# A change to a kernel

A Trainium2 kernel in raw Bass. Each change is traced through the code before it is run; then its result is given, and at the end why.

## The inputs

From the reference program:

~~~python
D_MODEL = 1024
BATCH = 1
SEQ = 4096
DEPTH = 1
DEC_BATCH = 8
DEC_SEQ = 4
PAST_LEN = 4096
PAGE_SIZE = 128
D_ATTN = D_MODEL // 2
D_RNN = D_MODEL // 2
D_MIX = D_ATTN + D_RNN
HEAD_DIM = 64
N_HEADS = D_ATTN // HEAD_DIM
N_KV_HEADS = 2
N_IDX_HEADS = 8
IDX_HEAD_DIM = 32
TOPK_MAX = 256
Q_BLOCK = 128
ROPE_THETA = 10000.0
CONV_WIDTH = 4
RG_BLOCKS = 8
RG_BLOCK_W = D_RNN // RG_BLOCKS
RG_C = 8.0
N_GROUPS = 4
EXPERTS_PER_GROUP = 8
N_EXPERTS = N_GROUPS * EXPERTS_PER_GROUP
TOP_K_IN_GROUP = 2
D_EXPERT = 256
MOE_BLOCK = 128
NORM_EPS = 1e-6
D_Q = N_HEADS * HEAD_DIM
D_KV = N_KV_HEADS * HEAD_DIM
D_IQ = N_IDX_HEADS * IDX_HEAD_DIM
SPLITS = (D_Q, D_KV, D_KV, D_IQ, IDX_HEAD_DIM, N_IDX_HEADS, D_RNN, D_RNN)
D_IN = D_Q + 2 * D_KV + D_IQ + IDX_HEAD_DIM + N_IDX_HEADS + 2 * D_RNN
kernel_name = 'hymba_dsa_rglru_hmoe_step'
~~~

The reference program's inputs, by name, type and shape:

~~~text
x_prompt: float32 [1, 4096, 1024]
x_sample: float32 [8, 4, 1024]
cache_k: float32 [1, 320, 128, 2, 64]
cache_v: float32 [1, 320, 128, 2, 64]
cache_idx_k: float32 [1, 320, 128, 32]
state_conv: float32 [1, 8, 3, 512]
state_rglru: float32 [1, 8, 512]
page_table: int32 [8, 32]
c_prompt: float32 [1, 1024]
c_sample: float32 [8, 1024]
ada_w: float32 [1, 1024, 6144]
ada_b: float32 [1, 6144]
norm1_g: float32 [1, 1024]
w_in: float32 [1, 1024, 2088]
conv_w: float32 [1, 4, 512]
conv_b: float32 [1, 512]
rg_wa: float32 [1, 8, 64, 64]
rg_ba: float32 [1, 512]
rg_wx: float32 [1, 8, 64, 64]
rg_bx: float32 [1, 512]
rg_lambda: float32 [1, 512]
attn_out_g: float32 [1, 512]
rnn_out_g: float32 [1, 512]
w_out: float32 [1, 1024, 1024]
norm2_g: float32 [1, 1024]
router_grp_w: float32 [1, 1024, 4]
router_grp_b: float32 [1, 4]
router_exp_w: float32 [1, 1024, 32]
router_exp_b: float32 [1, 32]
exp_w_gate: float32 [1, 32, 1024, 256]
exp_w_up: float32 [1, 32, 1024, 256]
exp_w_down: float32 [1, 32, 256, 1024]
final_g: float32 [1024]
~~~

## The kernel

This version passes the check below. Parts that the changes do not touch are left out, as marked.

~~~python
import math
from contextlib import ExitStack, contextmanager
import numpy as np
import concourse.bass as bass
from concourse import mybir
F32 = mybir.dt.float32
BF16 = mybir.dt.bfloat16
I32 = mybir.dt.int32
U32 = mybir.dt.uint32
ALU = mybir.AluOpType
ACT = mybir.ActivationFunctionType
AX = mybir.AxisListType
ds = bass.ds
P = 128
D = 1024
DC = D // P
SEQ = 4096
PT = SEQ // P
T = PT + 1
NS, DECQ = 8, 4
SR = NS * DECQ
# ... lines 22 to 27 left out
D_IN = 2088
# ... lines 29 to 32 left out
PAST = 4096
NEG = -3.0e38
DROP = -1.0e30
CUT = 512
# ... lines 37 to 44 left out
def phase_semaphore(nc, name):
    sem = nc.alloc_semaphore(name)
    yield sem
    nc.clear_and_free_semaphores([sem])
@contextmanager
def phase_end(nc):
    yield
    nc.all_engine_barrier()
# ... lines 53 to 55 left out
    def link(self, ins):
        self.n += 1
        ins.then_inc(self.sem, 1)
        self.e.wait_ge(self.sem, self.n)
# ... lines 60 to 68 left out
def rms_scale(v, ch, out, ssq, width, k):
    at = 1 if width == D else 2
    ch.link(v.tensor_tensor(out, ssq, k[:, at:at + 1], ALU.mult))
    ch.link(v.tensor_tensor(out, out, k[:, 3:4], ALU.add))
    return v.tensor_tensor(out, out, k[:, 0:1], ALU.pow)
def phase_ada(nc, A, S):
    with ExitStack() as ctx:
        ctx.enter_context(phase_end(nc))
        sb = lambda n, s, d=F32: ctx.enter_context(nc.sbuf_tensor(n, s, d))
        pb = lambda n, s: ctx.enter_context(nc.psum_tensor(n, s, F32))
        R = 1 + NS
        c = sb("ada_c", [R, D]); sg = sb("ada_sg", [R, D]); sc = sb("ada_sc", [R, D])
        cT = sb("ada_cT", [P, DC, R])
        w = sb("ada_w_sb", [P, 2, DC, CUT])
        mod = sb("ada_mod", [R, 6 * D]); bias = sb("ada_bias", [R, 6 * D])
        gain = sb("ada_gain", [R, 2, D])
        zero = sb("ada_zero", [P, D])
        pT = pb("ada_pT", [P, DC, 16]); pm = pb("ada_pm", [P, 2, CUT])
        s = {n: ctx.enter_context(phase_semaphore(nc, "ada_" + n)) for n in
             ("c_loaded", "sig", "silu", "transposed", "cT", "product", "summed", "gains", "zeroed", "stored", "own")}
        w_loaded = [ctx.enter_context(phase_semaphore(nc, f"ada_w_loaded{k}")) for k in range(2)]
        NW = 6 * D // CUT
        wv = A["ada_w"][0].rearrange("(c p) n -> p c n", p=P)
        with nc.Block() as block:
            @block.sync
            def _(e):
                e.dma_start(c[0:1, :], A["c_prompt"]).then_inc(s["c_loaded"], 16)
                e.dma_start(c[1:R, :], A["c_sample"]).then_inc(s["c_loaded"], 16)
# ... lines 97 to 102 stand in the diff
                e.dma_start(S["xs"][SR:P, :], zero[SR:P, :]).then_inc(s["stored"], 16)
                e.dma_start(S["attn"][PT * P + SR:NTOK, :], zero[0:P - SR, 0:RN]).then_inc(s["stored"], 16)
                e.dma_start(S["xs"][0:SR, :], A["x_sample"].rearrange("n t d -> (n t) d")).then_inc(s["stored"], 16)
                for k in range(RC):
                    e.dma_start(S["rnnT"][k, :, SEQ + SR:NTOK], zero[:, 0:P - SR]).then_inc(s["stored"], 16)
                e.wait_ge(s["stored"], 16 * (4 + RC))
            @block.gpsimd
            def _(e):
                e.memset(zero[:, :], 0.0).then_inc(s["zeroed"], 1)
            @block.scalar
            def _(e):
                e.dma_start(bias[:, :], A["ada_b"].partition_broadcast(R) if False else A["ada_b"][0:1, :].to_broadcast([R, 6 * D])).then_inc(s["c_loaded"], 16)
                e.dma_start(gain[:, 0, :], A["norm1_g"][0:1, :].to_broadcast([R, D])).then_inc(s["c_loaded"], 16)
                e.dma_start(gain[:, 1, :], A["norm2_g"][0:1, :].to_broadcast([R, D])).then_inc(s["c_loaded"], 16)
                e.wait_ge(s["c_loaded"], 80)
                e.activation(sg[:, :], c[:, :], ACT.Sigmoid).then_inc(s["sig"], 1)
            @block.vector
            def _(e):
                ch = Chain(e, s["own"])
                e.wait_ge(s["sig"], 1)
                e.wait_ge(s["c_loaded"], 80)
                e.tensor_tensor(sc[:, :], c[:, :], sg[:, :], ALU.mult).then_inc(s["silu"], 1)
                e.wait_ge(s["transposed"], 1)
                e.tensor_copy(cT[:, :, :], pT[:, :, 0:R]).then_inc(s["cT"], 1)
                for n in range(NW):
                    e.wait_ge(s["product"], n + 1)
                    at = slice(n * CUT, (n + 1) * CUT)
                    e.tensor_tensor(mod[:, at], pm[0:R, n % 2, :], bias[:, at], ALU.add).then_inc(s["summed"], 1)
                e.wait_ge(s["summed"], NW)
                for k, at in enumerate((1, 4)):
                    m = mod[:, at * D:(at + 1) * D]
                    e.scalar_tensor_tensor(m, m, 1.0, gain[:, k, :], ALU.add, ALU.mult).then_inc(s["gains"], 1)
            @block.tensor
            def _(e):
                e.wait_ge(s["silu"], 1)
                for k in range(DC):
                    last = e.transpose(pT[:, k, 0:R], sc[:, k * P:(k + 1) * P], S["ident"][0:R, 0:R])
                last.then_inc(s["transposed"], 1)
                e.wait_ge(s["cT"], 1)
                for n in range(NW):
                    e.wait_ge(w_loaded[n % 2], 16 * (n // 2 + 1))
                    wait(e, s["summed"], n - 1)
                    for k in range(DC):
                        last = e.matmul(pm[0:R, n % 2, :], cT[:, k, :], w[:, n % 2, k, :], start=k == 0, stop=k == DC - 1)
                    last.then_inc(s["product"], 1)
def load_mods(e, S, sem, pr, sa, which):
    n = 0
    for k, m in enumerate(which):
        at = slice(m * D, (m + 1) * D)
        e.dma_start(pr[:, k, :], S["mod"][0:1, at].to_broadcast([P, D])).then_inc(sem, 16)
        n += 1
        for q in range(NS):
            e.dma_start(sa[DECQ * q:DECQ * (q + 1), k, :],
                        S["mod"][1 + q:2 + q, at].to_broadcast([DECQ, D])).then_inc(sem, 16)
            n += 1
    return n
def phase_project(nc, A, S):
    with ExitStack() as ctx:
# ... lines 161 to 167 stand in the diff
        ssq = sb("pj_ssq", [P, 2]); rs = sb("pj_rs", [P, 2])
        rt = sb("pj_rope", [P, 2, 192])
        z = sb("pj_z", [P, 2, C_XR])
        ra = sb("pj_ra", [P, NH, 2, 32]); rb = sb("pj_rb", [P, NH, 2, 32])
# ... lines 172 to 176 left out
        qT = sb("pj_qT", [P, 2, 6, P])
        rest = sb("pj_rest", [P, 2, P])
        parts = sb("pj_iq_parts", [P, 2, 3, 2, P], BF16)
# ... lines 180 to 186 stand in the diff
            return not isinstance(t, int) or lo <= t < hi
        def steps(e, body, restart=None):
            for st in range(-3, 2):
# ... lines 190 to 203 left out
        def half(t):
            return t
        STORES = 18
# ... lines 207 to 213 stand in the diff
                    t = st + 3
                    if valid(t):
                        q = 1 - par
                        wait(e, s["xn"], t - 1)
# ... lines 218 to 220 left out
                    if valid(t):
                        q = 1 - par
                        wait(e, s["rope"], t - 1)
                        e.dma_start(rt[:, q, :], rows(A["rope_tab"], t)).then_inc(s[f"rt{q}"], 16)
                    t = st - 2
                    if valid(t):
                        q = par
                        e.wait_ge(s["rope"], t + 1)
                        e.wait_ge(s["qTb"], t + 1)
                        e.wait_ge(s["parts"], t + 1)
                        e.wait_ge(s["cm"], t + 1)
# ... lines 232 to 242 left out
                        for k in range(2):
                            outs.append((dst[k].rearrange("c p n -> p c n"), cm[:, q, k, :, :]))
# ... lines 245 to 247 left out
                        for j in range(4):
                            for k in range(3):
                                outs.append((dst[j][:, k], parts[32 * j:32 * j + 32, q, k, :, :]))
# ... lines 251 to 266 left out
            def _(e):
                e.memset(sa[:, :, :], 0.0).then_inc(s["zeroed"], 1)
                e.wait_ge(s["mods"], 16 * 18)
                ch = Chain(e, s["pool_own"])
                def body(st, par):
                    t = st + 2
                    if valid(t):
                        tab = sa if isinstance(t, int) and t == PT else pr
                        e.wait_ge(s["sq"], t + 1)
                        rms_scale(e, ch, rs[:, par:par + 1], ssq[:, par:par + 1], D, S["norm_k"]).then_inc(s["rs"], 1)
                        e.wait_ge(s["xn"], t + 1)
                        wait(e, s["Th"], t - 1)
                        e.tensor_tensor(h[:, par, :], xn[:, :], tab[:, 0, :], ALU.mult).then_inc(s["hmul"], 1)
                        e.wait_ge(s["hmul"], t + 1)
                        e.tensor_tensor(h[:, par, :], h[:, par, :], tab[:, 1, :], ALU.add).then_inc(s["h"], 1)
                    t = st - 1
                    if valid(t):
                        q = 1 - par
                        e.wait_ge(s["qTb"], t + 1)
                        if not isinstance(t, int) or t >= 2:
                            stored(e, t - 2, q)
                            e.sem_inc(s["tick"], 1)
# ... lines 289 to 291 left out
                        e.tensor_tensor(parts[:, q, 2, :, :], rest[:, :, :], parts[:, q, 1, :, :], ALU.subtract).then_inc(s["parts"], 1)
                        e.wait_ge(s["parts"], t + 1)
                steps(e, body, ch.restart)
            @block.scalar
            def _(e):
                def body(st, par):
                    t = st + 2
                    if valid(t):
                        loaded(e, "x", t, par)
                        wait(e, s["rs"], t - 1)
                        wait(e, s["sq"], t)
                        e.activation(sq[:, :], x[:, par, :], ACT.Square, accum_out=ssq[:, par:par + 1]).then_inc(s["sq"], 1)
                        e.wait_ge(s["rs"], t + 1)
                        wait(e, s["h"], t)
                        e.activation(xn[:, :], x[:, par, :], ACT.Copy, scale=rs[:, par:par + 1]).then_inc(s["xn"], 1)
                    t = st - 1
                    if valid(t):
                        q = 1 - par
                        e.wait_ge(s["Tqa"], t + 1)
                        if not isinstance(t, int) or t >= 2:
                            stored(e, t - 2, q)
                        e.activation(qT[:, q, 0:4, :], pTq[:, :, :], ACT.Copy).then_inc(s["qTa"], 1)
                    t = st + 1
                    if valid(t):
                        q = 1 - par
                        e.wait_ge(s["Th"], t + 1)
                        wait(e, s["pcm"], t - 1)
                        e.activation(hT[:, q, :, :], pTh[:, :, :], ACT.Copy).then_inc(s["hT"], 1)
                    t = st
                    if valid(t):
                        e.wait_ge(s["ptm"], t + 1)
# ... lines 323 to 326 left out
                        e.activation(z[:, par, 1024:C_XR], ptm[:, 2, 0:C_XR - 1024], ACT.Copy).then_inc(s["z"], 1)
                    t = st - 1
                    if valid(t):
                        q = 1 - par
                        e.wait_ge(s["Tqb"], t + 1)
# ... lines 332 to 334 left out
                        else:
                            at = ds(t * P, P) if not isinstance(t, int) else slice(t * P, (t + 1) * P)
                            e.activation(KT[:, at], pTq[:, 0, :], ACT.Copy)
                            e.activation(IKT[:, at], pTq[:, 3, :], ACT.Copy)
                        e.activation(qT[:, q, 4:6, :], pTq[:, 1:3, :], ACT.Copy).then_inc(s["qTb"], 1)
                    t = st
                    if valid(t):
                        e.wait_ge(s["pcm"], t + 1)
                        e.activation(cm[:, par, :, :, :].rearrange("p a b n -> p (a b) n"),
                                     pcm[:, :, :, :].rearrange("p a b n -> p (a b) n"), ACT.Copy).then_inc(s["cm"], 1)
                steps(e, body)
            @block.vector
            def _(e):
                ch = Chain(e, s["rope_own"])
                def rotate(dst, src, a, b, cos, sin, n, hw):
                    e.tensor_tensor(a, src, cos.unsqueeze(1).to_broadcast([P, n, 2, hw]) if n > 1 else cos, ALU.mult)
                    for k in range(2):
                        sn = sin[:, k, :]
                        if n > 1:
                            last = e.tensor_tensor(b[:, :, k, :], src[:, :, 1 - k, :], sn.unsqueeze(1).to_broadcast([P, n, hw]), ALU.mult)
# ... lines 355 to 358 left out
                def body(st, par):
                    t = st
                    if valid(t):
                        e.wait_ge(s["z"], t + 1)
                        loaded(e, "rt", t, par)
                        if not isinstance(t, int) or t >= 2:
                            stored(e, t - 2, par)
                            e.wait_ge(s["Tqb"], t - 1)
# ... lines 367 to 369 left out
                        for kv in range(NKV):
# ... lines 371 to 373 left out
                            rotate(dst, src, ra[:, sl], rb[:, sl], cq, sn, G, 32)
# ... lines 375 to 379 left out
                        e.tensor_copy(ikr[:, par, :, :], ja[:, :, :].rearrange("p a d -> p (a d)").unsqueeze(1).to_broadcast([P, 4, ID]))
                        if isinstance(t, int) and t == PT:
                            e.tensor_scalar(IW[:, PT, :], zz[:, C_IW:C_XR], 1.0 / 16, None, ALU.mult).then_inc(s["vk"], 1)
                        else:
                            e.tensor_scalar(IW[:, ds(t, 1), :] if not isinstance(t, int) else IW[:, t, :], zz[:, C_IW:C_XR], 1.0 / 16, None, ALU.mult)
                            e.tensor_copy(V[:, ds(t, 1), :] if not isinstance(t, int) else V[:, t, :], zz[:, C_V:C_IQ]).then_inc(s["vk"], 1)
                        e.wait_ge(s["vk"], t + 1)
                        e.engine_nop().then_inc(s["rope"], 1) if False else e.tensor_copy(rb[:, 0, 0, 0:1], rb[:, 0, 0, 1:2]).then_inc(s["rope"], 1)
# ... lines 388 to 395 stand in the diff
                        q = 1 - par
                        e.wait_ge(s["h"], t + 1)
                        wait(e, s["hT"], t)
                        for k in range(DC):
                            last = e.transpose(pTh[:, k, :], h[:, q, k * P:(k + 1) * P], ident)
                        last.then_inc(s["Th"], 1)
                    t = st - 1
                    if valid(t):
                        q = 1 - par
                        e.wait_ge(s["rope"], t + 1)
                        wait(e, s["qTb"], t)
                        for k in range(G):
                            last = e.transpose(pTq[:, k, :], qr[:, q, k, :, :].rearrange("p a d -> p (a d)"), ident)
                        last.then_inc(s["Tqa"], 1)
                    t = st
                    if valid(t):
                        e.wait_ge(s["hT"], t + 1)
                        wait(e, s["z"], t)
                        for n, (a, b) in enumerate(((0, 512), (512, 1024), (1024, C_XR))):
                            for k in range(DC):
                                last = e.matmul(ptm[:, n, 0:b - a], hT[:, par, k, :], w[:, k, a:b], start=k == 0, stop=k == DC - 1)
                        last.then_inc(s["ptm"], 1)
                    t = st - 1
                    if valid(t):
                        q = 1 - par
                        e.wait_ge(s["qTa"], t + 1)
                        e.transpose(pTq[:, 0, :], kr[:, q, :], ident)
                        for k in range(2):
                            e.transpose(pTq[:, 1 + k, :], iqr[:, q, k * P:(k + 1) * P], ident)
                        e.transpose(pTq[:, 3, :], ikr[:, q, :, :].rearrange("p a d -> p (a d)"), ident).then_inc(s["Tqb"], 1)
                    t = st
                    if valid(t):
                        wait(e, s["cm"], t)
                        for c in range(2 * RC):
                            for k in range(DC):
                                last = e.matmul(pcm[:, c // RC, c % RC, :], w[:, k, C_XR + c * P:C_XR + (c + 1) * P], hT[:, par, k, :],
                                                start=k == 0, stop=k == DC - 1)
                        last.then_inc(s["pcm"], 1)
                steps(e, body)
def phase_setup(nc, A, S):
    own = nc.alloc_semaphore("identity_steps")
    with nc.Block() as block:
        @block.gpsimd
        def _(e):
            for k, value in enumerate((-0.5, 1.0 / D, 1.0 / RN, EPS)):
                e.memset(S["norm_k"][:, k:k + 1], value)
            e.memset(S["ident"][:, :], 0.0).then_inc(own, 1)
# ... lines 443 to 446 left out
def phase_attend(nc, A, S):
    with ExitStack() as ctx:
        ctx.enter_context(phase_end(nc))
        sb = lambda n, s, d=F32: ctx.enter_context(nc.sbuf_tensor(n, s, d))
# ... lines 451 to 457 left out
        high = cum[:, :].bitcast(BF16)[:, 0:SEQ]; byte1 = cum[:, :].bitcast(BF16)[:, SEQ:2 * SEQ]
# ... lines 459 to 462 left out
        cand = sb("at_cand", [P, 1], I32); flip = sb("at_flip", [P, 1], I32); flipf = sb("at_flipf", [P, 1]); cnt = sb("at_cnt", [P, 1])
        need = sb("at_need", [P, 1]); sgn = sb("at_sgn", [P, 1]); low = sb("at_low", [P, 1]); tau = sb("at_tau", [P, 1]); found1 = sb("at_found", [P, 1])
# ... lines 465 to 472 left out
        s = {n: ctx.enter_context(phase_semaphore(nc, "at_" + n)) for n in names}
# ... lines 474 to 487 left out
        def steps(e, body, restart=None):
            def at(t):
# ... lines 490 to 511 left out
        with nc.Block() as block:
            @block.sync
            def _(e):
                e.dma_start(causal[:, :, :], A["causal_tab"].rearrange("p (a n) -> p a n", a=4)).then_inc(s["setup"], 16)
# ... lines 516 to 557 left out
            def _(e):
                def body(scored, counted, attended, done, par):
# ... lines 560 to 565 left out
                    def exp(h, c):
                        if c == 0:
                            e.wait_ge(s["rowmax"], 8 * attended[0] + h + 1)
                        row = sm[:, h % 2, c * CUT:(c + 1) * CUT]
                        e.activation(row, row, ACT.Exp, bias=negm[:, h:h + 1], scale=-1.0,
                                     accum_out=den[:, h, c:c + 1]).then_inc(s["exp"], 1)
# ... lines 572 to 588 left out
                    if scored:
# ... lines 590 to 595 left out
                        e.activation(high[:, 0:N], halves[:, :, 1], ACT.Copy).then_inc(s["split_high"], 1)
# ... lines 597 to 600 left out
            def _(e):
                ident = S["ident"][:, :]
                e.wait_ge(s["keys_stacked"], STACKED)
                def body(scored, counted, attended, done, par):
# ... lines 605 to 633 left out
                    def values(m):
# ... lines 635 to 662 left out
            def _(e):
                ch = Chain(e, s["own"])
                e.wait_ge(s["setup"], 16)
# ... lines 666 to 674 left out
                def body(scored, counted, attended, done, par):
# ... lines 676 to 679 left out
                    def add(h, c):
                        n = h * nkI + c
                        at = sc[:, c * CUT:(c + 1) * CUT]
# ... lines 683 to 688 left out
                                e.sem_inc(s["tick"], 1)
# ... lines 690 to 693 left out
                    def mask_scores():
                        e.wait_ge(s["acc"], baseI + 8 * nkI)
                        at = sc[:, (nkI - 1) * CUT:nkI * CUT]
                        ch.link(e.tensor_tensor(at, at, masked(scored[2]), ALU.add))
                        e.sem_inc(s["scored"], 1)
                    def read_logits(tile, h, c):
# ... lines 700 to 706 left out
                        e.sem_inc(s["tick"], 1)
                        at = slice(c * CUT, (c + 1) * CUT)
# ... lines 709 to 727 left out
                    def count(row, op, value):
                        ch.ready()
                        ch.then(e.tensor_scalar(eq[:, 0:row.shape[1]], row, value, None, op, ALU.add, accum_out=cnt[:, :]))
                    def sign(tile, hi):
                        e.wait_ge(s["split_high"], tile[0] + 1)
                        e.sem_inc(s["tick"], 1)
# ... lines 734 to 741 left out
                    def piece(tile, what, arg, third):
# ... lines 743 to 753 left out
                        elif what == "next":
                            row, above, found = (k1, hi, cand[:, :].bitcast(F32)) if arg == 1 else (k0, k1, found1[:, :])
# ... lines 756 to 758 left out
                                    e.sem_inc(s["tick"], 1)
# ... lines 760 to 835 left out
def phase_recur(nc, A, S):
    SEG = 2048
    with ExitStack() as ctx:
        ctx.enter_context(phase_end(nc))
        ctx.enter_context(nc.allow_non_contiguous_dma(reason="a few vectors laid along the partitions"))
        sb = lambda n, s, d=F32: ctx.enter_context(nc.sbuf_tensor(n, s, d))
# ... lines 842 to 861 left out
        with nc.Block() as block:
            @block.sync
            def _(e):
# ... lines 865 to 886 left out
                for c in range(RC):
                    q = c % 2
                    at = slice(c * P, (c + 1) * P)
# ... lines 890 to 917 left out
                    e.tensor_tensor(gg, src, src, ALU.mult).then_inc(s["pool_own"], 1)
                    e.wait_ge(s["pool_own"], 2 * n + 1)
                    e.tensor_scalar(gg, gg, 0.044715, 1.0, ALU.mult, ALU.add).then_inc(s["pool_own"], 1)
# ... lines 921 to 957 left out
            def _(e):
# ... lines 959 to 996 left out
                for n, (c, k) in enumerate(segs):
# ... lines 998 to 1018 left out
                    else:
                        at = lambda ap, j: ap[:, 0:l].rearrange("p (q t) -> p q t", t=DECQ)[:, :, j]
# ... lines 1021 to 1026 left out
def phase_mix(nc, A, S):
    with ExitStack() as ctx:
        ctx.enter_context(phase_end(nc))
        ctx.enter_context(nc.allow_non_contiguous_dma(reason="a few vectors laid along the partitions"))
        sb = lambda n, s, d=F32: ctx.enter_context(nc.sbuf_tensor(n, s, d))
# ... lines 1032 to 1071 left out
        with nc.Block() as block:
            @block.sync
            def _(e):
# ... lines 1075 to 1078 left out
                e.dma_start(wr[:, :, NG:], A["router_exp_w"][0].rearrange("(c p) n -> p c n", p=P)).then_inc(s["setup"], 16)
                e.dma_start(rbias[:, 0:NG], A["router_grp_b"][0:1, :].to_broadcast([P, NG])).then_inc(s["setup"], 16)
                e.dma_start(rbias[:, NG:], A["router_exp_b"][0:1, :].to_broadcast([P, NE])).then_inc(s["setup"], 16)
# ... lines 1082 to 1110 left out
            def _(e):
# ... lines 1112 to 1121 left out
                e.wait_ge(s["mods"], 16 * 27)
                e.wait_ge(s["zeroed"], 8)
                ch = Chain(e, s["pool_own"])
                def body(st, par):
                    t = st - 1
                    if valid(t):
                        wait(e, s["xn"], t)
                        e.wait_ge(s["sqx"], t + 1)
                        rms_scale(e, ch, rs[:, 2:3], ss[:, 2:3], D, S["norm_k"]).then_inc(s["rsx"], 1)
                    t = st + 1
                    if valid(t):
                        wait(e, s["ua"], 2 * t)
                        e.wait_ge(s["sqa"], t + 1)
                        rms_scale(e, ch, rs[:, 0:1], ss[:, 0:1], RN, S["norm_k"]).then_inc(s["rsa"], 1)
                        wait(e, s["u"], 2 * t)
                        e.wait_ge(s["ssb"], t + 1)
                        rms_scale(e, ch, rs[:, 1:2], ss[:, 1:2], RN, S["norm_k"]).then_inc(s["rsb"], 1)
                steps(e, body, ch.restart)
            @block.scalar
            def _(e):
                e.wait_ge(s["setup"], 16 * 7)
                for k in range(DC):
                    e.activation(w[:, k, :], w[:, k, :], ACT.Copy, scale=gc[:, k // RC, k % RC:k % RC + 1]).then_inc(s["wready"], 1)
                def body(st, par):
                    t = st - 1
                    if valid(t):
# ... lines 1148 to 1150 left out
                        e.activation(sqx[:, :], x1[:, 1 - par, :], ACT.Square, accum_out=ss[:, 2:3]).then_inc(s["sqx"], 1)
                        e.wait_ge(s["rsx"], t + 1)
                        wait(e, s["h2"], t)
                        e.activation(xn[:, :], x1[:, 1 - par, :], ACT.Copy, scale=rs[:, 2:3]).then_inc(s["xn"], 1)
                    def scaled(k):
                        e.wait_ge(s["aa"], 2 * st + k + 1)
                        e.activation(u[:, k * CUT:(k + 1) * CUT], pab[:, 0, :], ACT.Copy, scale=rs[:, 0:1]).then_inc(s["ua"], 1)
# ... lines 1158 to 1163 left out
                    if valid(t):
                        e.wait_ge(s["gmax"], t + 1)
                        e.activation(eg[:, :], lg[:, 0:NG], ACT.Exp, bias=k1[:, 1:2], accum_out=k1[:, 2:3]).then_inc(s["gsum"], 1)
# ... lines 1167 to 1172 left out
                    if valid(t):
                        e.wait_ge(s["Th"], t + 1)
                        wait(e, s["lg"], t)
                        e.activation(hT[:, :, :], pTh[:, :, :], ACT.Copy).then_inc(s["hT"], 1)
                    t = st + 1
                    if valid(t):
# ... lines 1179 to 1187 left out
                        e.activation(sqa[:, :], at_[:, q, :], ACT.Square, accum_out=ss[:, 0:1]).then_inc(s["sqa"], 1)
                steps(e, body)
            @block.tensor
            def _(e):
                ident = S["ident"][:, :]
                e.wait_ge(s["wready"], DC)
                e.wait_ge(s["zeroed"], 8)
                def body(st, par):
# ... lines 1196 to 1209 left out
                    if valid(t):
                        e.wait_ge(s["h2"], t + 1)
                        wait(e, s["hT"], t)
                        for k in range(DC):
                            last = e.transpose(pTh[:, k, :], h2[:, 1 - par, k * P:(k + 1) * P], ident)
                        last.then_inc(s["Th"], 1)
# ... lines 1216 to 1224 left out
                    if valid(t):
                        e.wait_ge(s["hT"], t + 1)
# ... lines 1227 to 1231 left out
                    if valid(t):
# ... lines 1233 to 1236 left out
                        last.then_inc(s["tick"], 1)
# ... lines 1238 to 1246 left out
            def _(e):
                ch = Chain(e, s["own"])
                e.wait_ge(s["setup"], 16 * 7)
# ... lines 1250 to 1256 left out
                def body(st, par):
                    def joined(k):
# ... lines 1259 to 1261 left out
                        e.scalar_tensor_tensor(u[:, z], pab[:, 1, :], rs[:, 1:2], u[:, z], ALU.mult, ALU.add).then_inc(s["u"], 1)
                    t = st - 1
                    if valid(t):
# ... lines 1265 to 1268 left out
                        wait(e, s["Th"], t - 1)
                        e.wait_ge(s["xn"], t + 1)
                        e.tensor_tensor(h2[:, q, :], xn[:, :], tab[:, 1, :], ALU.mult).then_inc(s["hmul"], 1)
                        e.wait_ge(s["hmul"], t + 1)
# ... lines 1273 to 1320 left out
                    if valid(t):
                        e.wait_ge(s["tick"], t + 1)
# ... lines 1323 to 1325 left out
                    if valid(t):
# ... lines 1327 to 1329 left out
                        ch.link(e.tensor_tensor(R[:, :], prk[:, 0, :], BASE[:, :], ALU.add))
                        e.tensor_tensor(BASE[:, :], prk[:, 1, :], BASE[:, :], ALU.add).then_inc(s["ranked"], 1)
                        e.wait_ge(s["ranked"], t + 1)
                        for k in range(2):
                            ch.link(e.tensor_tensor_reduce(junk[:, :], E[:, q, k, :, :].rearrange("p a b -> p (a b)"), R[:, :], 1.0, 0.0, ALU.mult, ALU.add, k1[:, 12 + k:13 + k]))
                            ch.link(e.tensor_copy(meta(2 + k), k1[:, 12 + k:13 + k]))
                steps(e, body, ch.restart)
def phase_sample(nc, A, S):
    SL = PAST // P
    QP_ = PAGE // SL
    NK = PAST + DECQ
    NR = NH * DECQ
    with ExitStack() as ctx:
        ctx.enter_context(phase_end(nc))
        ctx.enter_context(nc.allow_non_contiguous_dma(reason="a few vectors laid along the partitions"))
        sb = lambda n, s, d=F32: ctx.enter_context(nc.sbuf_tensor(n, s, d))
# ... lines 1346 to 1348 left out
        idx = sb("sa_idx", [P, NS], I32)
        K = sb("sa_K", [P, 2, SL * P]); V = sb("sa_V", [P, 2, SL * P]); IK = sb("sa_IK", [P, 2, SL * ID])
        IKT = sb("sa_IKT", [P, 2, 8, P]); KTs = sb("sa_KT", [P, 2, 4, P])
        IQB = sb("sa_IQB", [P, 4, IH, SR]); QB = sb("sa_QB", [P, NKV, G, SR]); W = sb("sa_W", [P, IH, SR])
# ... lines 1353 to 1358 stand in the diff
        ones = sb("sa_ones", [P, P]); rden = sb("sa_rden", [NR, 1]); o = sb("sa_o", [NR, 2, P]); vn = sb("sa_vn", [DECQ, NS, P])
        pA = pb("sa_pA", [P, 2, CUT]); pL = pb("sa_pL", [P, 3 * CUT]); pO = pb("sa_pO", [P, CUT]); pM = pb("sa_pM", [P, CUT]); pB = pb("sa_pB", [P, CUT])
        names = ("setup zeroed iws w ptf pidx idx pT ikT dots ndots rw ntr rows_T rows rowsn dropped dropT dT knT kT evk logit lg premax mpT mt mbd mb exps dsum den pv o "
                 "own act_own e0 e1 newl ndT ndc newlg").split()
        s = {n: ctx.enter_context(phase_semaphore(nc, "sa_" + n)) for n in names}
        kv_ld = [ctx.enter_context(phase_semaphore(nc, f"sa_kv_ld{k}")) for k in range(2)]; stored = [ctx.enter_context(phase_semaphore(nc, f"sa_stored{k}")) for k in range(2)]; ik_ld = [ctx.enter_context(phase_semaphore(nc, f"sa_ik_ld{k}")) for k in range(2)]
# ... lines 1365 to 1369 left out
        with nc.Block() as block:
            @block.sync
            def _(e):
                e.dma_start(pt_i[:, :], A["page_table"].rearrange("s g -> g s")).then_inc(s["setup"], 16)
                e.dma_start(spread[:, :], A["spread_tab"]).then_inc(s["setup"], 16)
                e.dma_start(off[:, :], A["quarter_tab"]).then_inc(s["setup"], 16)
                e.dma_start(selS[:, :], A["own_tab"]).then_inc(s["setup"], 16)
                e.dma_start(caus[:, :], A["newcausal_tab"]).then_inc(s["setup"], 16)
                for q in range(NS):
                    e.dma_start(vn[:, q, :], S["v_sample"][DECQ * q:DECQ * (q + 1), :]).then_inc(s["setup"], 16)
                e.dma_start(S["iws"].rearrange("h n -> n h"), S["IW"][0:SR, PT, :]).then_inc(s["iws"], 16)
                e.wait_ge(s["zeroed"], 5)
                for b in range(4):
                    for j in range(4):
                        e.dma_start(IQB[32 * b:32 * b + 32, b, :, :].rearrange("p (g j) n -> p g j n", j=4)[:, :, j, :],
                                    spill[32 * j:32 * j + 32, 4:6, 0:SR]).then_inc(s["setup"], 16)
                for kv in range(NKV):
                    e.dma_start(QB[HD * kv:HD * kv + HD, kv, :, :], spill[HD * kv:HD * kv + HD, 0:4, 0:SR]).then_inc(s["setup"], 16)
                e.wait_ge(s["iws"], 16)
                e.dma_start(W[:, :, :].rearrange("p h n -> p (h n)"),
                            S["iws"].rearrange("h n -> (h n)").unsqueeze(0).to_broadcast([P, IH * SR])).then_inc(s["setup"], 16)
# ... lines 1391 to 1434 left out
            def _(e):
                ident = S["ident"][:, :]
                e.wait_ge(s["ptf"], 1)
                e.matmul(pM[:, 0:NS], spread[:, :], pt[:, :], start=True, stop=True).then_inc(s["pidx"], 1)
                e.wait_ge(s["setup"], 16 * NSETUP)
# ... lines 1440 to 1453 left out
                e.transpose(pM[0:SR, 0:SR], nsc[:, :], ident[0:SR, 0:SR]).then_inc(s["rowsn"], 1)
# ... lines 1455 to 1464 left out
                e.transpose(pM[0:DECQ, 0:SR], drop[:, PAST:NK], ident[0:SR, 0:SR]).then_inc(s["ndT"], 1)
                e.wait_ge(s["dT"], 2)
                for q in range(NS):
# ... lines 1468 to 1472 left out
                    for c in range(9):
                        if c < 8:
                            n = 8 * q + c
                            wait(e, s["evk"], n - 1)
                            for j in range(4):
                                last = e.transpose(pA[:, n % 2, j * P:(j + 1) * P], K[:, par, (4 * c + j) * P:(4 * c + j + 1) * P], ident)
# ... lines 1479 to 1489 left out
                    e.transpose(pB[0:NR, 0:P], mp[:, :], ident).then_inc(s["mt"], 1)
# ... lines 1491 to 1498 left out
            def _(e):
                ch = Chain(e, s["own"])
                e.wait_ge(s["setup"], 16 * NSETUP)
# ... lines 1502 to 1518 left out
                e.sem_inc(s["e0"], 1)
                e.wait_ge(s["rowsn"], 1)
                ch.link(e.tensor_tensor(nblk[:, :, :], pM[0:SR, 0:SR].rearrange("p (q t) -> p q t", t=DECQ), selS[:, :].rearrange("p (q t) -> p q t", t=DECQ), ALU.mult))
# ... lines 1522 to 1536 stand in the diff
                count(ALU.is_gt, thr)
                ch.link(e.tensor_scalar(need[:, :], cnt[:, :], -1.0, float(TOPK), ALU.mult, ALU.add))
                ch.link(e.tensor_scalar(eq[:, :], row[:, :], thr, None, ALU.is_equal))
                ch.link(e.tensor_tensor_scan(cum[:, :], eq[:, :], eq[:, :], 0.0, ALU.add, ALU.bypass))
                ch.link(e.scalar_tensor_tensor(eq[:, :], cum[:, :], need[:, :], eq[:, :], ALU.is_gt, ALU.mult))
                ch.link(e.scalar_tensor_tensor(drop[:, :], row[:, :], thr, eq[:, :], ALU.is_lt, ALU.add))
# ... lines 1543 to 1548 left out
                for q in range(NS):
# ... lines 1550 to 1555 left out
                    e.tensor_tensor(lgt[0:DECQ, SL, :].rearrange("p (k t) -> p k t", t=DECQ), pM[0:DECQ, 0:NR].rearrange("p (k t) -> p k t", t=DECQ),
                                    dropped(slice(0, DECQ), SL).unsqueeze(1).to_broadcast([DECQ, NH, DECQ]), ALU.add).then_inc(s["newl"], 1)
                    e.wait_ge(s["logit"], 8 * q + 8)
                    e.tensor_tensor(lgt[:, 0:SL, :].rearrange("p l (k t) -> p l k t", t=DECQ), pL[:, 0:SL * NR].rearrange("p (l k t) -> p l k t", l=SL, t=DECQ),
                                    dropped(slice(0, P), slice(0, SL)).unsqueeze(2).to_broadcast([P, SL, NH, DECQ]), ALU.add).then_inc(s["premax"], 1)
# ... lines 1561 to 1565 left out
                    e.tensor_scalar(dg[:, :], S["ident"][0:NR, 0:NR], mt[:, :], None, ALU.mult).then_inc(s["mbd"], 1)
# ... lines 1567 to 1569 left out
                    e.tensor_tensor(lgt[:, :, :], lgt[:, :, :], mb[:, :].unsqueeze(1).to_broadcast([P, SL + 1, NR]), ALU.subtract).then_inc(s["lg"], 1)
# ... lines 1571 to 1597 left out
def phase_dispatch(nc, A, S):
    with ExitStack() as ctx:
        ctx.enter_context(phase_end(nc))
        sb = lambda n, s, d=F32: ctx.enter_context(nc.sbuf_tensor(n, s, d))
# ... lines 1602 to 1607 left out
        s = {n: ctx.enter_context(phase_semaphore(nc, "dp_" + n)) for n in names}
        DEST, TOK, WIDX = S["DEST"], S["TOK"], S["WIDX"]
        with nc.Block() as block:
            @block.sync
            def _(e):
                e.dma_start(slots[:, :], A["slot_tab"][0:1, :].to_broadcast([P, NB])).then_inc(s["setup"], 16)
# ... lines 1614 to 1631 left out
            def _(e):
# ... lines 1633 to 1646 left out
                e.wait_ge(s["setup"], 16)
# ... lines 1648 to 1653 left out
def phase_experts(nc, A, S):
    with ExitStack() as ctx:
        ctx.enter_context(phase_end(nc))
        sb = lambda n, s, d=F32: ctx.enter_context(nc.sbuf_tensor(n, s, d))
# ... lines 1658 to 1664 left out
        s = {n: ctx.enter_context(phase_semaphore(nc, "ex_" + n)) for n in names}
# ... lines 1666 to 1687 left out
        with nc.Block() as block:
            @block.gpsimd
            def _(e):
                def body(st, par):
                    column = lambda ap, b: ap[:, b:b + 1] if isinstance(b, int) else ap[:, ds(b, 1)]
                    b = st + 2
                    if valid(b):
# ... lines 1695 to 1699 left out
                        e.sem_inc(s["tick"], 1)
# ... lines 1701 to 1703 left out
                    if valid(b):
# ... lines 1705 to 1711 left out
                        for dst, src in ((wg, wgv), (wu, wuv)):
                            e.sem_inc(s["tick"], 1)
# ... lines 1714 to 1716 left out
                        e.sem_inc(s["tick"], 1)
# ... lines 1718 to 1733 left out
            def _(e):
                ident = S["ident"][:, :]
                def body(st, par):
# ... lines 1737 to 1755 left out
                    if valid(b):
                        q = 1 - par
                        pair(e, "d", b, q, 1)
                        e.wait_ge(s["hT"], b + 1)
# ... lines 1760 to 1765 left out
                    if valid(b):
                        e.wait_ge(s["g"], b + 1)
                        wait(e, s["hT"], b)
# ... lines 1769 to 1797 left out
            def _(e):
                def body(st, par):
                    b = st
                    if valid(b):
# ... lines 1802 to 1808 left out
                        e.tensor_copy(hT[:, :, :], pH[:, :, :]).then_inc(s["hT"], 1)
                steps(e, body)
def phase_combine(nc, A, S):
    with ExitStack() as ctx:
        ctx.enter_context(phase_end(nc))
        sb = lambda n, s, d=F32: ctx.enter_context(nc.sbuf_tensor(n, s, d))
# ... lines 1815 to 1818 left out
        s = {n: ctx.enter_context(phase_semaphore(nc, "cb_" + n)) for n in names}
# ... lines 1820 to 1842 left out
        with nc.Block() as block:
            @block.sync
            def _(e):
                e.dma_start(fg[:, :], A["final_g"].unsqueeze(0).to_broadcast([P, D])).then_inc(s["setup"], 16)
# ... lines 1847 to 1866 left out
            def _(e):
                e.memset(sa[:, :, :], 0.0).then_inc(s["zeroed"], 1)
                e.wait_ge(s["mods"], 16 * 9)
                e.wait_ge(s["setup"], 16)
                ch = Chain(e, s["own"])
                def body(st, par):
                    t = st + 1
                    if valid(t):
# ... lines 1875 to 1883 left out
                        for k, dst in enumerate((ya, yb)):
                            e.sem_inc(s["tick"], 1)
# ... lines 1886 to 1888 left out
                    if valid(t):
                        wait(e, s["v"], t)
                        e.wait_ge(s["sq"], t + 1)
                        rms_scale(e, ch, rs[:, :], ss[:, :], D, S["norm_k"]).then_inc(s["rs"], 1)
                steps(e, body, ch.restart)
            @block.scalar
            def _(e):
                def body(st, par):
# ... lines 1897 to 1904 left out
                    if valid(t):
                        e.wait_ge(s["rs"], t + 1)
                        wait(e, s["out"], t)
                        e.activation(v[:, :], xx[:, 1 - par, :], ACT.Copy, scale=rs[:, :]).then_inc(s["v"], 1)
                    t = st
                    if valid(t):
                        e.wait_ge(s["xx"], t + 1)
                        wait(e, s["rs"], t)
                        wait(e, s["sq"], t)
                        e.activation(sq[:, :], xx[:, par, :], ACT.Square, accum_out=ss[:, :]).then_inc(s["sq"], 1)
                steps(e, body)
            @block.vector
            def _(e):
                e.wait_ge(s["setup"], 16)
                e.wait_ge(s["zeroed"], 1)
                e.wait_ge(s["mods"], 16 * 9)
# ... lines 1921 to 1943 left out
def build(nc, A, S):
    for name, shape, dtype in (
            ("ident", [P, P], F32), ("norm_k", [P, 4], F32),
            ("IW", [P, T, IH], F32),
            ("newT", [P, 2, SR], F32),
            ("BASE", [P, NE], F32),
            ("META", [P, T, 6], F32),
            ("IOTA", [P, NE], F32), ("IOTAI", [P, NE], I32), ("DEC8", [P, EG], F32), ("DECI", [P, EG], I32),
# ... lines 1952 to 1962 stand in the diff
    phase_mix(nc, A, S)
    phase_dispatch(nc, A, S)
    phase_experts(nc, A, S)
    phase_combine(nc, A, S)
_OUT = [("y_prompt", [SEQ, D], (1, SEQ, D)), ("y_sample", [SR, D], (NS, DECQ, D)),
# ... lines 1968 to 1971 left out
_SCRATCH = [("mod", [1 + NS, 6 * D], F32), ("xs", [P, D], F32), ("attn", [NTOK, RN], F32), ("qT", [NTOK, 6 * P], F32),
            ("xrT", [RC, P, NTOK], F32), ("ygT", [RC, P, NTOK], F32), ("rnnT", [RC, P, NTOK], F32), ("iws", [IH, SR], F32), ("iq_parts", [T * 3 * ID, IH * P], BF16),
            ("x1", [NTOK, D], F32), ("h2", [NTOK, D], F32), ("slot_tok", [NB * P, 1], I32), ("ys", [NB * P, D], F32)]
# ... lines 1975 to 1978 left out
    arrays, A, S = {}, {}, {}
# ... lines 1980 to 1982 left out
        A[name] = nc.dram_tensor(f"in_{name}", a.shape, mybir.dt.from_np(a.dtype), kind="ExternalInput").ap()
    for name, shape, _ in _OUT:
        S[name] = nc.dram_tensor(f"out_{name}", shape, F32, kind="ExternalOutput").ap()
    for name, shape, dtype in _SCRATCH:
        S[name] = nc.dram_tensor(f"scratch_{name}", shape, dtype, kind="Internal").ap()
# ... lines 1988 to 1990 left out
~~~

## The check

Each version is built for the chip and then run in the instruction-level simulator with its race detector on. The run must end, and the outputs must be finite and agree with the reference within bounds. A version can fail by a data race, a semaphore race, a deadlock, NaN or inf, wrong values, a read of memory that it has not written, or a refusal by the build. The simulator fills memory that was never written with NaN and refuses most reads of bytes that still belong to an earlier tile.

## Change 1, to the kernel above

~~~diff
--- before.py
+++ after.py
@@ -97,6 +97,7 @@
                 for n in range(NW):
                     wait(e, s["product"], n - 1)
                     e.dma_start(w[:, n % 2], wv[:, :, n * CUT:(n + 1) * CUT]).then_inc(w_loaded[n % 2], 16)
+                e.dma_start(S["w_in"][:, :, :], A["w_in"][0].rearrange("(c p) n -> p c n", p=P)).then_inc(S["w_in_loaded"], 16)
                 e.wait_ge(s["gains"], 2)
                 e.dma_start(S["mod"], mod[:, :]).then_inc(s["stored"], 16)
                 e.wait_ge(s["zeroed"], 1)
@@ -161,7 +162,6 @@
         ctx.enter_context(phase_end(nc))
         sb = lambda n, s, d=F32: ctx.enter_context(nc.sbuf_tensor(n, s, d))
         pb = lambda n, s: ctx.enter_context(nc.psum_tensor(n, s, F32))
-        w = sb("pj_w", [P, DC, D_IN])
         pr = sb("pj_mod_prompt", [P, 2, D]); sa = sb("pj_mod_sample", [P, 2, D])
         x = sb("pj_x", [P, 2, D]); sq = sb("pj_sq", [P, D], BF16); xn = sb("pj_xn", [P, D]); h = sb("pj_h", [P, 2, D])
         hT = sb("pj_hT", [P, 2, DC, P])
@@ -180,7 +180,7 @@
         cm = sb("pj_cm", [P, 2, 2, RC, P])
         pTh = pb("pj_pTh", [P, DC, P]); ptm = pb("pj_ptm", [P, 3, CUT]); pTq = pb("pj_pTq", [P, 4, P]); pcm = pb("pj_pcm", [P, 2, RC, P])
         KT, IKT, V, IW = S["KT"], S["IKT"], S["V"], S["IW"]
-        names = ("setup tick mods zeroed sq rs xn hmul h Th hT ptm z rope_own pool_own Tqa Tqb pcm qTa qTb parts cm rope "
+        names = ("tick mods zeroed sq rs xn hmul h Th hT ptm z rope_own pool_own Tqa Tqb pcm qTa qTb parts cm rope "
                  "vk x0 x1 rt0 rt1 st0 st1 newT").split()
         s = {n: ctx.enter_context(phase_semaphore(nc, "pj_" + n)) for n in names}
         def valid(t, lo=0, hi=T):
@@ -207,7 +207,6 @@
         with nc.Block() as block:
             @block.sync
             def _(e):
-                e.dma_start(w[:, :, :], A["w_in"][0].rearrange("(c p) n -> p c n", p=P)).then_inc(s["setup"], 16)
                 e.wait_ge(s["zeroed"], 1)
                 load_mods(e, S, s["mods"], pr, sa, (1, 0))
                 def body(st, par):
@@ -388,8 +387,8 @@
                 steps(e, body, ch.restart)
             @block.tensor
             def _(e):
-                ident = S["ident"][:, :]
-                e.wait_ge(s["setup"], 16)
+                ident, w = S["ident"][:, :], S["w_in"]
+                e.wait_ge(S["w_in_loaded"], 16)
                 def body(st, par):
                     t = st + 1
                     if valid(t):
@@ -1353,6 +1352,7 @@
         rw = sb("sa_rw", [P, 8, 4, IH, DECQ]); SC = sb("sa_SC", [P, SL, SR])
         nrw = sb("sa_nrw", [SR, IH, SR]); nsc = sb("sa_nsc", [SR, SR]); nblk = sb("sa_nblk", [SR, NS, DECQ]); selS = sb("sa_selS", [SR, NS * DECQ]); caus = sb("sa_caus", [SR, DECQ])
         row = sb("sa_row", [SR, NK]); junk = sb("sa_junk", [SR, NK], BF16); eq = sb("sa_eq", [SR, NK], BF16); cum = sb("sa_cum", [SR, NK]); drop = sb("sa_drop", [SR, NK])
+        high = sb("sa_high", [SR, NK], BF16)
         cand = sb("sa_cand", [SR, 1], I32); flip = sb("sa_flip", [SR, 1], I32); cnt = sb("sa_cnt", [SR, 1]); need = sb("sa_need", [SR, 1]); m1 = sb("sa_m1", [SR, 1])
         dT = sb("sa_dT", [P, SL + 1, SR])
         lgt = sb("sa_lgt", [P, SL + 1, NR]); mp = sb("sa_mp", [P, NR]); mt = sb("sa_mt", [NR, 1]); dg = sb("sa_dg", [NR, NR]); mb = sb("sa_mb", [P, NR]); dp = sb("sa_dp", [P, NR])
@@ -1522,15 +1522,16 @@
                 ch.link(e.tensor_reduce(row[:, PAST:NK], nblk[:, :, :].rearrange("p q t -> p t q"), AX.X, ALU.add))
                 ch.link(e.tensor_tensor(row[:, PAST:NK], row[:, PAST:NK], caus[:, :], ALU.add))
                 e.wait_ge(s["rows"], 8)
-                def count(op, value):
-                    ch.link(e.tensor_scalar(junk[:, :], row[:, :], value, None, op, ALU.add, accum_out=cnt[:, :]))
+                def count(op, value, values=row):
+                    ch.link(e.tensor_scalar(junk[:, :], values[:, :], value, None, op, ALU.add, accum_out=cnt[:, :]))
+                ch.link(e.tensor_copy(high[:, :], row[:, :].bitcast(BF16).rearrange("p (n k) -> p n k", k=2)[:, :, 1]))
                 count(ALU.is_ge, 0.0)
                 ch.link(e.tensor_scalar(need[:, :], cnt[:, :], TOPK - 0.5, None, ALU.is_lt))
                 ch.link(e.tensor_scalar(m1[:, :], need[:, :], -1.0, None, ALU.mult))
                 ch.link(e.tensor_copy(cand[:, :], m1[:, :]))
                 ch.link(e.tensor_scalar(cand[:, :], cand[:, :], 1 << 30, None, ALU.bitwise_xor))
                 for b in range(30, -1, -1):
-                    count(ALU.is_ge, cand[:, :].bitcast(F32))
+                    count(ALU.is_ge, cand[:, :].bitcast(F32), high if b > 15 else row)
                     ch.link(e.tensor_scalar(flip[:, :], cnt[:, :], TOPK - 0.5, float(1 << b), ALU.is_lt, ALU.mult))
                     ch.link(e.scalar_tensor_tensor(cand[:, :], cand[:, :], (1 << (b - 1)) if b else 0, flip[:, :], ALU.bitwise_xor, ALU.bitwise_xor))
                 thr = cand[:, :].bitcast(F32)
@@ -1952,11 +1953,12 @@
             ("DEST", [P, 2, T], I32), ("TOK", [P, NB], I32), ("WIDX", [P, NB], I32)):
         S[name] = nc.alloc_sbuf_tensor("keep_" + name, shape, dtype)
     phase_setup(nc, A, S)
-    phase_ada(nc, A, S)
     with ExitStack() as ctx:
         for name, shape in (("KT", [P, SEQ]), ("IKT", [P, SEQ]), ("V", [P, PT, P])):
             S[name] = ctx.enter_context(nc.sbuf_tensor("keep_" + name, shape, F32))
-        phase_project(nc, A, S)
+        with nc.sbuf_tensor("keep_w_in", [P, DC, D_IN], F32) as S["w_in"], phase_semaphore(nc, "w_in_loaded") as S["w_in_loaded"]:
+            phase_ada(nc, A, S)
+            phase_project(nc, A, S)
         phase_attend(nc, A, S)
     phase_sample(nc, A, S)
     phase_recur(nc, A, S)
~~~

### Trace

1. The hunks, in order.
   - `phase_ada` sync queue: a new DMA fills `S["w_in"]` and adds 16 to `S["w_in_loaded"]`.
   - `phase_project`: `pj_w` is removed, `setup` is dropped from `names`, and the old load is removed.
   - Project tensor queue: `w` is bound to `S["w_in"]`, and the wait moves to `S["w_in_loaded"]`, 16.
   - `phase_sample`: a new `high`, [32, 4100] BF16.
   - Sample vector queue: `count` gains `values`, a strided copy fills `high`, and passes 30 to 16 read it.
   - `build`: KT, IKT and V now open before `phase_ada`. `keep_w_in` and the semaphore surround ada and project, and close before `phase_attend`.

2. Space in ada, bytes per partition.
   - c, sg and sc take 12288, cT 288, w 32768, mod 24576, bias 24576, gain 8192 and zero 4096. The sum is 106784.
   - KT, IKT and V add 49152. `keep_w_in` adds 8·2088·4 = 66816. The total is 222752.
   - The printed keeps are ident 512, norm_k 16, IW 1056, newT 256, BASE 128, META 792, IOTA and IOTAI 256, DEC8 and DECI 64, and DEST 264. That is 3344, plus TOK and WIDX at 4·NB each. With NB near 97 this is about 4120, for about 226872.
   - The SBUF page of the Trainium skill gives 229376 active and about 212992 once descriptor scratch is reserved.

3. Which of the two limits binds can be tested against project before the change.
   - Printed there: w 66816, pr and sa 16384, x 8192, sq 2048, xn 4096, h 8192, hT 8192, ssq and rs 16, rt 1536, z 8512, ra and rb 4096, qT 6144, rest 1024, parts 3072, cm 16384. The sum is 154704.
   - The indices used on qr, kr, iqr and ikr imply 4096, 1024, 2048 and 1024 more, for 162896.
   - With 49152 and about 4120 the total is about 216168, above 212992, and that version builds. The full scratch carveout is therefore not subtracted here.
   - Against 229376, ada has about 2.5 KB left. A small risk of a refusal remains.

4. Does the w_in data arrive before its first read? The tensor queue does `e.wait_ge(S["w_in_loaded"], 16)` before its body. One DMA adds 16 once. The DMA page of the Trainium skill says the full 16 means all data landed. No other printed line increments this semaphore, and it stays allocated through both phases. The matmuls at `w[:, k, a:b]` and `w[:, k, C_XR + ...]` come after that wait, so RAW closes for tile 0 and tile 32 alike.

5. Are bytes shared between ada and w_in? `keep_w_in` is live while every ada tensor is live, so the addresses are disjoint. The DMA may outlive ada, but project's tensors are also allocated beside it. After project, its bytes pass to attend behind project's `all_engine_barrier`. The last readers are the matmuls before that barrier.

6. Removing `setup` from project: the printed users were the load and the tensor wait, and both are gone. No printed line uses `s["setup"]` in project.

7. The bf16 search. `high` takes element 1 of each bf16 pair, the upper half of the fp32 word, by a linked copy after `rows` ≥ 8. The tail columns 4096 to 4099 were linked before it. The copy is SBUF to SBUF on VectorE with an element-aligned start, so it is legal.
   - Positive side: cand starts at 0x40000000. For b = 30 to 16 its low 16 bits are zero, so truncated ≥ cand equals full ≥ cand.
   - Negative side: −1 xor 1<<30 gives 0xBFFFFFFF, with low bits all ones. A magnitude is at most that cand exactly when its upper half is at most cand's upper half. The counts agree.
   - At b = 16 the xor sets up bit 15, and b = 15 then reads `row`. The last trip, b = 0, also reads `row` and xors 0.
   - −3e38 truncates toward zero and stays finite. Counts go to the fp32 `cnt`, and at most 4100 is exact. Values hold.

8. Sample space: `high` adds 8200 bytes. The printed K and V give 65536, IK and IKT 16384, row, cum and drop 49200, and junk, eq and high 24600. With the smaller tensors this is near 190 KB, clear of ada's total.

9. The life of the semaphore. `phase_semaphore` does `yield sem`, then `nc.clear_and_free_semaphores([sem])`. Inside each phase but `phase_setup`, `ctx.enter_context(phase_end(nc))` is entered first, so the ExitStack runs it last: the phase's clears are followed by `nc.all_engine_barrier()`. That orders each clear before the next phase's increments.

10. Is the new clear followed by a barrier too? The `with ... as S["w_in"], phase_semaphore(...)` closes after `phase_project` has returned, so after project's barrier. Its clear is emitted next, and then `phase_attend(nc, A, S)` starts. The opening lines of attend enter `phase_end` (a barrier only at exit), allocate, and open a Block. No printed line puts a barrier between the clear and attend's queues.

11. Who meets that clear? The number is free when `names` of attend is allocated. It was taken before all ada and project numbers, and it is released last. Either a lowest-first or a last-freed pool hands it to one of attend's first names. The sync queue there begins with `e.dma_start(causal...).then_inc(s["setup"], 16)`, and the vector queue waits on `s["setup"]`, 16. The clear sits on one engine and the increment on another. The architecture page of the Trainium skill says engines run in parallel and meet only through semaphores. If the number is reused, the clear may wipe an early increment, and nothing orders it with the wait. The attend names and the allocator's order are left out, so which name receives the number is not certain.

12. Could the Block opening order it? The existing `phase_end` places its barrier after the clears although a Block follows in the next phase. That suggests the opening is not relied on as a barrier. No printed line settles it.

13. Weighing. The matmul reads of w_in close by the 16 wait, the search is exact, and ada's space fits closely with a small risk. The open place is the clear of `w_in_loaded` after the last barrier, with reuse in attend likely. The forecast is a semaphore race, with a pass possible if the number is not reused early or the clear carries its own ordering.

Verdict before the run: it fails with a semaphore race (chance of passing: 40 in 100).

### Result

The version was refused by the build.

~~~text
AssertionError: ran out of SBUF while allocating tensor ada_bias (dt.float32[9, 6144]); need 24576B, have 22720B (base=206624, top=229344)
  line 1990, in kernel: build(nc, A, S)
  line 1960, in build: phase_ada(nc, A, S)
  line 83, in phase_ada: mod = sb("ada_mod", [R, 6 * D]); bias = sb("ada_bias", [R, 6 * D])
  line 77, in <lambda>: sb = lambda n, s, d=F32: ctx.enter_context(nc.sbuf_tensor(n, s, d))
~~~

## Trying a fix

`ada_bias` needs 24576 of the 22720 bytes between base 206624 and top 229344. Below base stand 49152 for KT, IKT and V, 66816 for `keep_w_in`, 12288, 288, 32768 and 24576 of ada, and 20736 more, likely keeps plus reserved scratch. Step 3 excluded that scratch by counting `cm` as 16384; its shape gives 8192. Gain and zero follow, so ada is short 36864 - 22720 = 14144. Opening the new tensors around `phase_ada` sets it off. A repair must free 14144 and keep the early load. KT and IKT lie idle through ada, and each is exactly one 16384-byte half of `ada_w_sb`; sharing them preserves allocation nesting. The clear of `w_in_loaded` also lacks the barrier that follows other phase clears, so `phase_end` goes around it.

~~~diff
--- before.py
+++ after.py
@@ -80,5 +80,5 @@
         c = sb("ada_c", [R, D]); sg = sb("ada_sg", [R, D]); sc = sb("ada_sc", [R, D])
         cT = sb("ada_cT", [P, DC, R])
-        w = sb("ada_w_sb", [P, 2, DC, CUT])
+        w = [S[name][:, :].rearrange("p (c n) -> p c n", c=DC) for name in ("KT", "IKT")]
         mod = sb("ada_mod", [R, 6 * D]); bias = sb("ada_bias", [R, 6 * D])
         gain = sb("ada_gain", [R, 2, D])
@@ -97,5 +97,5 @@
                 for n in range(NW):
                     wait(e, s["product"], n - 1)
-                    e.dma_start(w[:, n % 2], wv[:, :, n * CUT:(n + 1) * CUT]).then_inc(w_loaded[n % 2], 16)
+                    e.dma_start(w[n % 2], wv[:, :, n * CUT:(n + 1) * CUT]).then_inc(w_loaded[n % 2], 16)
                 e.dma_start(S["w_in"][:, :, :], A["w_in"][0].rearrange("(c p) n -> p c n", p=P)).then_inc(S["w_in_loaded"], 16)
                 e.wait_ge(s["gains"], 2)
@@ -145,5 +145,5 @@
                     wait(e, s["summed"], n - 1)
                     for k in range(DC):
-                        last = e.matmul(pm[0:R, n % 2, :], cT[:, k, :], w[:, n % 2, k, :], start=k == 0, stop=k == DC - 1)
+                        last = e.matmul(pm[0:R, n % 2, :], cT[:, k, :], w[n % 2][:, k, :], start=k == 0, stop=k == DC - 1)
                     last.then_inc(s["product"], 1)
 def load_mods(e, S, sem, pr, sa, which):
@@ -1957,5 +1957,5 @@
         for name, shape in (("KT", [P, SEQ]), ("IKT", [P, SEQ]), ("V", [P, PT, P])):
             S[name] = ctx.enter_context(nc.sbuf_tensor("keep_" + name, shape, F32))
-        with nc.sbuf_tensor("keep_w_in", [P, DC, D_IN], F32) as S["w_in"], phase_semaphore(nc, "w_in_loaded") as S["w_in_loaded"]:
+        with nc.sbuf_tensor("keep_w_in", [P, DC, D_IN], F32) as S["w_in"], phase_end(nc), phase_semaphore(nc, "w_in_loaded") as S["w_in_loaded"]:
             phase_ada(nc, A, S)
             phase_project(nc, A, S)
~~~

Ada drops 32768 bytes and ends at 206624 - 32768 + 36864 = 210720, below 229344. Project ends near 224592 and sample near 212000, so both should fit. Ada's matmuls finish reading KT and IKT before its barrier, and project writes them after it. The added barrier orders the clear before attend. What remains is a small risk in left-out allocations and in a DMA outstanding across ada's barrier. A pass is likely. Chance of passing: 85 in 100.

The patched version passed the check.

The patched version passed the check, though it was not run on a chip. The run confirms that ada, project and sample fit once `w` shares the bytes of KT and IKT, so the patch cures the overflow and keeps the early load. KT and IKT can no longer be filled during ada. The `phase_end` hunk was not tested alone, so the run does not prove it was needed. The forecast's totals for project and sample rest partly on left-out lines.

## Why change 1 failed

Tensors that `nc.sbuf_tensor` holds open together take separate SBUF bytes, so a phase allocated this way must fit together with everything opened around it. The allocator's own count decides this; the scratch figure is from the SBUF page of the Trainium skill, and that it lies inside base is likely. Before the change `phase_ada` closed before KT, IKT, V and `pj_w` opened, so ada's 106784 bytes shared SBUF only with the small keeps.

On a chip. The build refuses this version, so no program exists and nothing reaches a chip.

The trace in hindsight. Step 3 went wrong. It counted "cm 16384", but `cm = sb("pj_cm", [P, 2, 2, RC, P])` is 2·2·4·128·4 = 8192, so the printed sum is 146512, not 154704. With the trace's implied tensors, 49152 and 4120, the old project phase comes to 207976, below 212992. "The full scratch carveout is therefore not subtracted here" rested on that slip alone. Step 2's own total of about 226872 already exceeded 212992 by about 13.9 KB, so a correct shape would have pointed to a refusal by the build. Step 3's "ada has about 2.5 KB left" is false as well: ada was 14144 bytes short. Step 13 repeated the error with "ada's space fits closely with a small risk".

Steps 10 and 11 name a possible second fault, the clear of `w_in_loaded` with no printed barrier before attend. The failing version was refused before it could run, so whether that clear would race is not known. In the patched version `phase_end(nc)` is entered just before the semaphore, so its barrier comes right after the clear and before `keep_w_in` is released. In the kernel before the change, the semaphores of each printed phase that enters `phase_end` first were cleared before that phase's barrier.

To carry over. When a change lengthens the life of large SBUF tensors across an earlier phase, sum that phase against the limit less the descriptor scratch, and recount every shape before using an older phase's total to argue that the scratch is not charged.
